# A change to a kernel

A Trainium2 kernel in raw Bass. Each change is traced through the code before it is run; then its result is given, and at the end why.

## The inputs

From the reference program:

~~~python
D_MODEL = 1024
BATCH = 1
SEQ = 256
DEPTH = 2
HEAD_DIM = 64
N_HEADS = D_MODEL // HEAD_DIM
N_HEADS_A = N_HEADS // 4
N_HEADS_B = N_HEADS // 4
N_HEADS_C = N_HEADS - N_HEADS_A - N_HEADS_B
WIDTH_A = N_HEADS_A * HEAD_DIM
WIDTH_B = N_HEADS_B * HEAD_DIM
WIDTH_C = N_HEADS_C * HEAD_DIM
DIFF_DIM = HEAD_DIM // 2
ROPE_THETA = 500000.0
ROPE_FRACTION = 4
Q_BLOCK = 128
MOBA_BLOCK = 256
MOBA_TOPK = 3
MOBA_Q_CHUNK = 32
DILATED_PATTERNS = ((128, 1), (512, 4), (2048, 16))
SW_BLOCK = 128
D_FF = ((8 * D_MODEL // 3 + 255) // 256) * 256
CONV_WIDTH = 3
EPS = 1e-6
NEG_INF = -1e30
DEPTH_2 = 1
SSM_WIDTH = D_MODEL // 2
SSM_GROUP = 16
SSM_GROUPS = SSM_WIDTH // SSM_GROUP
SSM_STATE = 64
DT_MIN = 1e-3
DT_MAX = 1e-1
ATTN_HEADS = 8
ATTN_KV_HEADS = 2
ATTN_WIDTH = ATTN_HEADS * HEAD_DIM
IDX_HEADS = 8
IDX_DIM = 32
TOPK_MAX = 256
ROPE_THETA_2 = 10000.0
NEG_BIG = -1e30
PEER_HEADS = 8
PEER_KEYS = 128
PEER_EXPERTS = PEER_KEYS * PEER_KEYS
PEER_KEY_DIM = 128
PEER_TOPK = 16
def setup_inputs(seed=0):
    out = dict(first_inputs(seed))
    for name, value in second_inputs(seed + 1).items():
        if name != "x":
            out[name + "_2"] = value
    return out
def setup_inputs(seed=0):
    import zlib
    import numpy as np
    out = dict(_drawn_inputs(seed))
    spreads = {}
    factors = {'a_re_2': 200.0,
     'norm_f_g_2': 22.961,
     'a_im_2': 32.4,
     'log_dt_2': 34.992,
     'b_re_2': 35.432,
     'b_im_2': 35.992,
     'c_re_2': 38.952,
     'c_im_2': 38.976}
    for name, (base, spread) in spreads.items():
        noise = np.random.default_rng([zlib.crc32(name.encode()), seed]).standard_normal(out[name].shape)
        drawn = base * np.exp(spread * noise) if base else spread * noise
        out[name] = __import__('jax').numpy.asarray(drawn.astype(out[name].dtype))
    for name, factor in factors.items():
        out[name] = (out[name] * factor).astype(out[name].dtype)
    return out
~~~

## The kernel

This version passes the check below. Parts that the changes do not touch are left out, as marked.

~~~python
import math
from contextlib import ExitStack
import numpy as np
import concourse.bass as bass
from concourse import mybir
F32 = mybir.dt.float32
F32R = mybir.dt.float32r
I32 = mybir.dt.int32
U32 = mybir.dt.uint32
BF16 = mybir.dt.bfloat16
ALU = mybir.AluOpType
ACTF = mybir.ActivationFunctionType
# ... lines 13 to 46 left out
    def wait_ge(self, signal, *events):
        if not events:
            value = signal.n
        elif self.counting:
            value = 0
        else:
            value = max(signal.values[ev] for ev in events)
        if value > self.met.get(signal.name, 0):
            self.met[signal.name] = value
            self.e.wait_ge(signal.sem, value)
# ... lines 57 to 68 left out
def program(nc, x_d, pos_d, consts_d, smalls_d, win_d, wout_d, wup_d, wdown_d, rows_d, wu_d, wqkv_d, wqk_d, wga_d, wsm_d,
            wglu_d, wsu_d, wau_d, wout2_d, wpq_d, keys_d, ut_d, vt_d, out_d, spill_d):
    with ExitStack() as ctx:
# ... lines 72 to 78 left out
        hw, sel_s = scoped(ctx, "hw", 2048), scoped(ctx, "sel_s", 2048)
# ... lines 80 to 123 left out
        pe_out, act_out, dve_out, pool_out = [signal(n) for n in ("pe_out", "act_out", "dve_out", "pool_out")]
# ... lines 125 to 163 left out
        held, halves_of, before, halved = [], [], {}, {}
# ... lines 165 to 238 left out
            return sml_s[:, c:c + n]
        def hT(k, cols):
            return hTh[:, k, cols], hTl[:, k, cols]
        iota = con(K_IOTA, 128)
        maskC = con(K_MC, 512).rearrange("p (t k) -> p t k", t=2)
        maskD = con(K_MD, 512).rearrange("p (t k) -> p t k", t=2)
        pos_i = stat(2).bitcast(I32)
        neghalf = stat(8)
        ss, ms, rstd, rstg, sqg = stat(4), stat(2), stat(2), stat(2), stat(2)
        iot = stat(16)
        iob = stat(64).bitcast(BF16)
        posf = stat(2)
        ang, ra, rb, rn = stat(24), stat(24), stat(24), stat(24)
        cosP, sinP = stat(24), stat(24)
        cosp = cosP.rearrange("p (t f) -> p t f", t=2)
        sinp = sinP.rearrange("p (t f) -> p t f", t=2)
        ldt, are, aim = sml(S_LDT, 16), sml(S_ARE, 16), sml(S_AIM, 16)
        dt_, xr, th, rr, fr = [stat(16) for _ in range(5)]
        sn, cn, sh, e1, kr, ki = [stat(16) for _ in range(6)]
        t16 = [stat(16) for _ in range(4)]
        lam = [stat(1) for _ in range(DEPTH)]
        lj, l1, l2 = stat(32), stat(1), stat(1)
        gd = [sml(S_GD + 64 * i, 64) for i in range(DEPTH)]
        mx, den, rden = stat(44), stat(44), stat(44)
        rlam = [stat(4) for _ in range(2)]
        m8 = stat(8)
        convs = [sml(S_CONV + 176 * L, 176).rearrange("p (n j) -> p n j", j=4) for L in range(DEPTH)]
        cb = [[att[:, 768 * s + 256 * j:768 * s + 256 * j + 256] for j in range(3)] for s in range(4)]
        ta = headtmp[:, 0:256].rearrange("p (h d) -> p h d", h=4)
        tb = headtmp[:, 256:512].rearrange("p (h d) -> p h d", h=4)
        NB = 4
        DIFF, DIL0, DIL1, CAUSAL = range(4)
        qk_cols = [768 * g + 128 * j for g in range(4) for j in range(4)]
        view = [qkv[:, :, 768 * g:768 * g + 512].rearrange("p t (u d) -> p t u d", d=32 if g == DIFF else 64) for g in range(4)]
        out_bank = {DIFF: (4, 7), DIL0: (4, 4), DIL1: (7, 7), CAUSAL: (4, 4)}
        maps1 = []
        for t in range(2):
            for u in range(8):
                o = 32 * (u % 4)
                maps1.append((t + 1, qkT[o:o + 32, u // 4, tcols(t)], qkT[o:o + 32, 2 + u // 4, 0:128 * t + 128],
                              [qkv[:, k, 512 + 64 * (u // 2):576 + 64 * (u // 2)] for k in range(2)],
                              maskC[:, t, 0:128 * t + 128], 32 ** -0.5, out_bank[DIFF][t], 64 * u, DIFF))
        for g in (DIL0, DIL1, CAUSAL):
            if g == CAUSAL:
                maps1 += [None] * NB
            for t in range(2):
                for h in range(4):
                    o = 64 * (h % 2)
                    maps1.append((t + 1, qkT[o:o + 64, 4 * g + h // 2, tcols(t)], qkT[o:o + 64, 4 * g + 2 + h // 2, 0:128 * t + 128],
                                  [qkv[:, k, 768 * g + 512 + 64 * h:768 * g + 576 + 64 * h] for k in range(2)],
                                  (maskC if g == CAUSAL else maskD)[:, t, 0:128 * t + 128], 0.125, out_bank[g][t], 256 * t + 64 * h, g))
        N_ATT = len(maps1)
        OPENING, L_EXPS = (0, 8, 10, 12, 13), (9, 11)
        STATES = (9, 10, 11)
        def held_by(maps, i):
            while i >= NB:
                i -= NB
                if maps[i]:
                    return i
            return None
        def score_bank(i):
            return i % 2 if i < 32 else 3 * (i % 2)
        def turn_bank(c):
            return 2 + c // 2 % 2 if c < 32 else 2
        def pair_of(maps, c):
            return [i for i in (c, c + 1) if 0 <= i < len(maps) and maps[i]]
        def turned_pair(maps, buf, c):
            n = 128 * maps[c][0]
            return [a.rearrange("p (i k) -> p i k", i=2)[:, :, 0:n] for a in
                    (buf[:, 2048 + 256 * (c % NB):2560 + 256 * (c % NB)], banks[turn_bank(c)][:, :])]
        att2 = tab_s[:, 0:3072]
        kk_s, ki_s = tab_s[:, 4096:4608], tab_s[:, 4608:4864]
        rel = [sel_s[:, 0:1024].rearrange("p (h s) -> p h s", h=8), tab_s[:, 0:2048].rearrange("p (h s) -> p h s", h=8)]
        sc = [sel_s[:, 1024 + 256 * t:1280 + 256 * t] for t in range(2)]
        mask2 = [sel_s[:, 1536 + 256 * t:1792 + 256 * t] for t in range(2)]
        ya = tab_s[:, 3072:4096].rearrange("p (t n) -> p t n", t=2)
        ropeQ_tmp = [gates[:, 0, 1024:1664], gates[:, 1, 1024:1664], tab_s[:, 0:640], tab_s[:, 4096:4736]]
        ropeI_tmp = [gates[:, 0, 1664:1952], gates[:, 1, 1664:1952], tab_s[:, 640:928], tab_s[:, 4736:5024]]
        FILL = [3, 3, 3, 3, 3, 2, 2, 2]
        N_ROPE, N_REL = 2, 7
# ... lines 319 to 325 stand in the diff
        Br = [ssb[:, 1024 + 512 * j:1536 + 512 * j].rearrange("p (n c) -> p n c", n=16) for j in range(2)]
        tmpb = ssb[:, 2048:2560].rearrange("p (n c) -> p n c", n=16)
        Cr, nCi = cw[:, 0:512], cw[:, 512:1024]
        nCr = gy[:, 2:4, :].rearrange("p i t -> p (i t)")
        prod, *turned_z = [a.rearrange("p (a b t) -> p a b t", a=2, b=2) for a in (ssb[:, 0:1024], ssb[:, 1024:2048], ssv[:, 512:1536])]
        w_in, z = [a.rearrange("p (a t) -> p a t", a=2) for a in (ssb[:, 2048:2560], ssv[:, 0:512])]
        dsk = sml(S_DSK, 4)
        kk2 = kk_s.rearrange("p (t h r d) -> p t h r d", t=2, h=2, r=2)
        ki4 = ki_s.rearrange("p (t r d) -> p t r d", t=2, r=4)
        srcs2 = [proj[:, :, 128 * j:128 * j + 128] for j in range(4)]
        srcs2 += [kk_s.rearrange("p (t c) -> p t c", t=2)[:, :, 128 * j:128 * j + 128] for j in range(2)]
        srcs2 += [proj[:, :, 768 + 128 * j:896 + 128 * j] for j in range(2)]
        srcs2 += [ki_s.rearrange("p (t c) -> p t c", t=2)]
        maps2 = []
        for t in range(2):
            for h in range(8):
                o = 64 * (h % 2)
                maps2.append((t + 1, qT2[o:o + 64, h // 2, tcols(t)], qT2[o:o + 64, 4 + h // 4, 0:128 * t + 128],
                              [proj[:, k, 640 + 64 * (h // 4):704 + 64 * (h // 4)] for k in range(2)],
                              mask2[t][:, 0:128 * t + 128], 0.125, 4 + t, 64 * h, t))
        H = H_s[:, :].rearrange("p (j t) -> p j t", j=128)
        R_AT = 16800
        assert R_AT >= K_W - 128 + S_W + 8192 + 6144
        r_at = [R_AT]
        def RT(n):
            r_at[0] += n
            assert r_at[0] <= 32768
            return H_s[:, r_at[0] - n:r_at[0]]
        pqT = RT(4096).rearrange("p (n t) -> p n t", n=16)
        S = RT(4096).rearrange("p (t n c) -> p t n c", t=2, n=16)
        v16 = RT(256).rearrange("p (n k) -> p n k", n=16)
        i16 = RT(256).bitcast(U32).rearrange("p (n k) -> p n k", n=16)
        if16 = RT(256).rearrange("p (n k) -> p n k", n=16)
        tops = RT(128).rearrange("p (h k) -> p h k", h=8)
        pos = RT(128).bitcast(U32).rearrange("p (h k) -> p h k", h=8)
        pa, pb = RT(128), RT(128)
        pau, pbu = RT(128).bitcast(U32), RT(128).bitcast(U32)
        gt = RT(128).rearrange("p (h k) -> p h k", h=8)
        zs = RT(8)
        sel = RT(256).rearrange("p (a n) -> p a n", a=2)
        cand = RT(2048).rearrange("p (h c) -> p h c", h=8)
        oh = RT(2048).rearrange("p (h k j) -> p h k j", h=8, k=16)
        selG, sel1, sel2 = [xs[:, 256 * j:256 * j + 256] for j in range(3)]
        oneh = [xs[:, 768 + 256 * j:1024 + 256 * j] for j in range(5)] + [oh_s[:, 256 * j:256 * j + 256] for j in range(4)]
        oneh = [a.rearrange("p (s n) -> p s n", s=2) for a in oneh]
        N_OH = len(oneh)
        def gate_bank(g):
            return (2, 3, 6, 7)[g % 4]
        def hid_bank(j):
            return (0, 1, 4, 5)[j % 4]
        def gated_before(j):
            return min(max(j - J_GATE, 0), N_GR)
        bank_of = {}
        def ps(*item):
            return banks[bank_of[item]][:, :]
        def parts(st, q0, q1):
            return [(k, n) for k, n in (((0, 2), (2, 2), (4, 4)) if st[0] in ("n", "f") else ((0, 4), (4, 4))) if 4 * q0 <= k < 4 * q1]
        def part_of(st, k):
            return max(k0 for k0, n in parts(st, 0, 2) if k0 <= k)
        def quad(bank, n=4):
            return bank[:, 0:n * 128].rearrange("p (k c) -> p k c", k=n)
        down_order = [(f, t) for f in range(NTILE - 4) for t in range(2)]
        down_order += [(f, t) for t in range(2) for f in range(NTILE - 4, NTILE)]
        att_steps = [[2 * (k - 7)] if k >= 7 else [] for k in range(24)]
        OUT_STEPS = [((34, ), ()), ((), ()), ((36, ), (38, )), ((40, ), (42, )), ((44, ), (46, )), ((), ()), ((), ()), ((), ())]
        OUT_TURNS = {0: (DIFF, DIL0), 1: (DIL1, ), 5: (CAUSAL, )}
        ROPES = {3: DIFF, 11: DIL0, 15: DIL1, 23: CAUSAL}
        QK_TURNS = {7: (0, 2), 13: (4, ), 14: (6, ), 17: (8, ), 18: (10, )}
        def sp(q):
            q.e.dma_start(x[:, 1, :], x_d[:, 1, :]).then_inc(x1_in.up("x"), 16)
            for i in range(n_units):
                j = held[i]
                if j is not None and plan[j][2]:
                    q.wait_ge(lo_out(j), ("lo", j))
                elif j is not None:
                    q.wait_ge(used_by(j), ("used", j))
                q.e.dma_start(raw_of(i), plan[i][0]).then_inc(slot_in[slot[i]].up(("raw", i)), 16)
            for t in range(2):
                q.wait_ge(dve_out, ("fin", t))
                q.e.dma_start(out_d[tcols(t), :], x[:, t, :]).then_inc(out_sent.up(("out", t)), 16)
            q.wait_ge(out_sent, ("out", 0), ("out", 1))
        def pe(p):
# ... lines 408 to 502 left out
            def run(gen):
                for _ in gen:
# ... lines 505 to 553 left out
            for L in range(DEPTH):
# ... lines 555 to 616 left out
                for k in range(24):
                    next(slabs)
# ... lines 619 to 658 left out
                acc = [[rot() for _ in range(2)] for _ in range(2)]
# ... lines 660 to 757 left out
            for m in range(8):
                for f in range(FILL[m]):
                    next(fill)
# ... lines 761 to 767 left out
            next(fill)
            next(fill)
# ... lines 770 to 809 left out
            for c in range(0, 20, 2):
                scores("d", maps2, c, sel_ready)
                weights_turned("d", maps2, att2, c - 2)
                weighted("d", maps2, att2, c - 4)
                if c in (10, 18):
                    emptied[4 + c // 18] = (dve_out, ("ya", c // 18))
                if c in C_GATES:
                    next(fill)
# ... lines 818 to 821 left out
                if c in C_WSU:
                    next(up)
# ... lines 824 to 860 left out
            def sel_turned(t):
# ... lines 862 to 864 left out
                for j, src in enumerate((gt.rearrange("p h k -> p (h k)"), sel[:, 0, :], sel[:, 1, :])):
                    m = p.e.transpose(banks[b][:, j * 128:(j + 1) * 128], src, ids[:, :])
                m.then_inc(pe_out.up(("sel", t)), 1)
# ... lines 868 to 905 left out
        def act(a):
# ... lines 907 to 1121 left out
            for m, f in [(m, f) for m in range(8) for f in range(FILL[m])]:
# ... lines 1123 to 1131 left out
                next(fill)
# ... lines 1133 to 1142 left out
            for c in range(0, 20, 2):
                if c == C_GLU:
                    for _ in fill:
                        pass
                for i in pair_of(maps2, c):
                    exps("d", maps2, att2, i)
                weights_copied("d", maps2, att2, c - 2)
# ... lines 1150 to 1179 left out
                    do(S[:, t, n:n + 4, :], quad(ps("S", t, n)), ACTF.Copy, ("S", t, n))
# ... lines 1181 to 1220 left out
        def dve(v):
# ... lines 1222 to 1424 left out
            for L in range(DEPTH):
# ... lines 1426 to 1456 left out
                def att_step(c):
# ... lines 1458 to 1463 left out
                    for _ in range(2):
                        for g in later:
                            next(g, None)
# ... lines 1467 to 1478 left out
                for k in range(24):
# ... lines 1480 to 1486 left out
                    if L == 0 and k in OPENING:
                        next(opening_, None)
                    qk_turned(QK_TURNS.get(k, ()))
                    stream(first["win", L] + k)
                    if L == 0 and k in STATES:
                        next(constants_, None)
# ... lines 1493 to 1529 left out
                for f in range(NTILE):
# ... lines 1531 to 1538 left out
                    if L == 0 and f >= 2:
                        next(constants_, None)
                tables = phase_tables(L)
                for f, t in down_order:
                    if f >= 3:
                        next(tables, None)
# ... lines 1545 to 1596 left out
                    v.wait_ge(pe_out, ("mm", "u", c))
                    copy(uT[:, c, :], ps("u", c)[:, 0:256], ("ev", "u", c), alone=True)
                stream(first["wu"] + c)
            v.wait_ge(pe_out, ("BT", 0))
            copy(BT[:, 0], quad(ps("BT", 0)), ("BT", 0), alone=True)
            fill = [first["wqkv"]]
            def projections(n):
                for _ in range(n):
                    stream(fill[0])
                    fill[0] += 1
            def skipped(n):
                i = n // 4
                v.wait_ge(pe_out, ("ys", n))
                stt(gy[:, i, :], uT[:, i, :], dsk[:, i:i + 1], ps("ys", i)[:, 0:256], ALU.mult, ALU.add, ("gy", i))
            def chosen():
                for t in range(2):
                    s_, m_ = sc[t][:, 0:128 * t + 128], mask2[t][:, 0:128 * t + 128]
                    for h in range(8):
                        r, wcol = rel[t][:, h, :], proj[:, t, 1056 + h:1057 + h]
                        v.wait_ge(act_out, ("rel", 4 * t + h % 4))
                        if h == 0:
                            ts(s_, r, wcol, None, ALU.mult, None)
                        else:
                            stt(s_, r, wcol, s_, ALU.mult, ALU.add)
                        if h % 2:
                            yield
                    stt(s_, s_, 0.0625, maskC[:, t, 0:128 * t + 128], ALU.mult, ALU.add)
                    for r in range(8):
                        v.wait_ge(dve_out)
                        v.e.max(m8, s_).then_inc(dve_out.up(), 1)
                        v.wait_ge(dve_out)
                        v.e.match_replace(s_, m8, s_, TAKEN).then_inc(dve_out.up(), 1)
                        yield
                    ts(m_, s_, -2e38, NEG, ALU.is_gt, ALU.mult)
                    tt(m_, m_, maskC[:, t, 0:128 * t + 128], ALU.add, ("sel", t))
            choice = chosen()
            def product(n):
                cs = tab_s[:, :].rearrange("p (a n t) -> p a n t", a=2, n=16)[:, :, n, :]
                csb = cs.unsqueeze(1).broadcast_to([128, 2, 2, 256])
                bv = ps("bu", n)[:, :].rearrange("p (a t) -> p a t", a=2)
                v.wait_ge(pe_out, ("bu", n))
                v.wait_ge(act_out, ("tab", 1), ("BT", 1))
                tt(prod, bv.unsqueeze(2).broadcast_to([128, 2, 2, 256]), csb, ALU.mult, ("prod", n))
            def products_summed(n):
                v.wait_ge(dve_out)
                tt(w_in[:, 0, :], prod[:, 0, 0, :], prod[:, 1, 1, :], ALU.add, ("w", n, 0), alone=True)
                tt(w_in[:, 1, :], prod[:, 1, 0, :], prod[:, 0, 1, :], ALU.subtract, ("w", n, 1), alone=True)
            def scanned(n):
                if n:
                    v.wait_ge(pool_out, ("prod", n - 1))
                for j in range(2):
                    v.wait_ge(dve_out, ("w", n, j))
                    v.e.tensor_tensor_scan(z[:, j, :], rr[:, n:n + 1].broadcast_to([128, 256]), w_in[:, j, :], 0.0, ALU.mult, ALU.add
                                           ).then_inc(dve_out.up(("z", n)), 1)
            product(0)
            for n in range(16):
                products_summed(n)
                scanned(n)
                if n < 15:
                    product(n + 1)
                if n % 4 == 1 and n > 1:
                    skipped(n - 2)
                if n == 2 * N_ROPE + 1:
                    cosA = con(K_CA, 64).rearrange("p (t f) -> p t f", t=2)
                    sinA = con(K_SA, 64).rearrange("p (t f) -> p t f", t=2)
                    v.wait_ge(act_out, ("ev", "wqkv", 1, 1))
                    rope(proj[:, :, 0:640].rearrange("p t (u d) -> p t u d", d=64), 32, cosA, sinA, ropeQ_tmp, "ropeQ")
                for _ in range(CHOICE.get(n, 0)):
                    next(choice)
            skipped(15)
            def gated_slab(tag, which, n, t):
                sl = gates[:, t, which * 1024 + n * 512:which * 1024 + (n + 1) * 512]
                v.wait_ge(pe_out, ("mm", tag, n, t))
                tt(sl, ps(tag, n, t)[:, :], sl, ALU.mult, ("ga" if which else "gs", n, t))
                if which:
                    s0 = gates[:, t, n * 512:(n + 1) * 512]
                    tt(s0, s0, sl, ALU.add, ("me", n, t))
            v.wait_ge(act_out, "gelu")
            for c in range(0, 20, 2):
                if c == 8:
# ... lines 1677 to 1686 stand in the diff
                        tt(gt2[:, 2 * n:2 * n + 2, :], gy[:, 2 * n:2 * n + 2, :], banks[7 - n][:, :].rearrange("p (c t) -> p c t", c=2), ALU.mult, ("glu", n))
                if c in (C_WSU[1] + 2, C_WSU[3] + 2):
                    for t in range(2):
                        gated_slab("wsu", 0, (c - C_WSU[1]) // 6, t)
                if c in (10, 18):
                    t = c // 18
                    r = rden[:, 8 * t:8 * t + 8]
                    v.wait_ge(act_out, ("ex", "d", 8 * t + 7))
                    reciprocal(r, den[:, 8 * t:8 * t + 8])
                    v.wait_ge(pe_out, ("pv", "d", 8 * t + 7))
                    tt(ya[:, t, :].rearrange("p (h d) -> p h d", h=8), banks[4 + t][:, :].rearrange("p (h d) -> p h d", h=8),
                       r.unsqueeze(2).broadcast_to([128, 8, 64]), ALU.mult, ("ya", t))
                if c == C_WAU:
                    gated_slab("wau", 1, 0, 0)
            gated_slab("wau", 1, 1, 0)
            gated_slab("wau", 1, 0, 1)
            turned("me", (0, ), 2)
            gated_slab("wau", 1, 1, 1)
            turned("me", (1, ), 2)
            to_norm(("f", 2), "wout2", first["wout2"], first["row", "f", 2], gates[:, :, 1024:2048], ("xa", 2))
            for c in range(16):
                if c % 2 == 0:
                    v.wait_ge(pe_out, ("mm", "pq", c))
                    copy(pqT[:, c, :], ps("pq", c)[:, 0:256], ("ev", "pq", c), alone=True)
                stream(first["wpq"] + c)
            for t in range(2):
                for n in (0, 8):
                    v.wait_ge(pe_out, ("S", t, n))
                    copy(S[:, t, n:n + 4, :], quad(ps("S", t, n)), ("S", t, n), alone=True)
            stream(first["keys"])
            stream(first["keys"] + 1)
            def top16(values, index, s_, ev=None):
                v.wait_ge(dve_out)
                v.e.max(values[:, 0:8], s_).then_inc(dve_out.up(), 1)
                v.wait_ge(dve_out)
                v.e.max_index(index[:, 0:8], values[:, 0:8], s_).then_inc(dve_out.up(), 1)
                v.wait_ge(dve_out)
                v.e.match_replace(s_, values[:, 0:8], s_, TAKEN).then_inc(dve_out.up(), 1)
                v.wait_ge(dve_out)
                v.e.max(values[:, 8:16], s_).then_inc(dve_out.up(), 1)
                v.wait_ge(dve_out)
                v.e.max_index(index[:, 8:16], values[:, 8:16], s_).then_inc(dve_out.up(), 1)
            def routing(t):
                v.wait_ge(act_out, ("S", t, 12))
                for n in range(16):
                    top16(v16[:, n, :], i16[:, n, :], S[:, t, n, :])
                    yield
                vv = v16.rearrange("p (h c) k -> p h c k", c=2)
                tt(cand.rearrange("p h (i j) -> p h i j", i=16), vv[:, :, 0, :].unsqueeze(3).broadcast_to([128, 8, 16, 16]),
                   vv[:, :, 1, :].unsqueeze(2).broadcast_to([128, 8, 16, 16]), ALU.add)
                for h in range(8):
                    top16(tops[:, h, :], pos[:, h, :], cand[:, h, :])
                    yield
                if t:
                    v.wait_ge(pe_out, ("sel", t - 1))
                tt(gt, tops, tops[:, :, 0:1].broadcast_to([128, 8, 16]), ALU.subtract, ("top", t))
                posf_ = pos.rearrange("p h k -> p (h k)")
                ts(pau, posf_, 4, None, ALU.logical_shift_right, None)
                ts(pbu, posf_, 15, None, ALU.bitwise_and, None)
                copy(pa, pau)
                copy(pb, pbu)
                copy(if16, i16)
                yield
                ifv = if16.rearrange("p (h c) k -> p h c k", c=2)
                for c, pp in ((0, pa), (1, pb)):
                    tt(oh, pp.rearrange("p (h k) -> p h k", h=8).unsqueeze(3).broadcast_to([128, 8, 16, 16]),
                       iot.unsqueeze(1).unsqueeze(1).broadcast_to([128, 8, 16, 16]), ALU.is_equal)
                    yield
                    tt(oh, oh, ifv[:, :, c, :].unsqueeze(2).broadcast_to([128, 8, 16, 16]), ALU.mult)
                    reduce_sum(sel[:, c, :].rearrange("p (h k) -> p h k", h=8), oh)
                    yield
                v.wait_ge(act_out, ("gt", t))
                reduce_sum(zs, gt)
                reciprocal(zs, zs)
                tt(gt, gt, zs.unsqueeze(2).broadcast_to([128, 8, 16]), ALU.mult, ("picked", t))
            def sel_turned(t):
                bank = banks[2 + t]
                v.wait_ge(pe_out, ("sel", t))
                v.wait_ge(spilled, "spill")
                copy(sel1[:, tcols(t)], bank[:, 128:256])
# ... lines 1767 to 1788 left out
            for j in range(128):
                if j in J_SEL:
                    for _ in steps:
# ... lines 1792 to 1795 left out
                next(steps, None)
                if j % 5 == 4:
                    next(steps, None)
# ... lines 1799 to 1828 left out
        def pool(g):
# ... lines 1830 to 1926 left out
            def projections(n):
                for _ in range(n):
# ... lines 1929 to 1943 left out
            for _ in range(25):
# ... lines 1945 to 1972 left out
        def _(e):
            sp(Engine(e, False))
        @block.scalar
        def _(e):
            act(Engine(e, False))
        @block.vector
        def _(e):
            dve(Engine(e, False))
        @block.tensor
        def _(e):
            pe(Engine(e, False))
        @block.gpsimd
        def _(e):
# ... lines 1986 to 2088 left out
~~~

## The check

Each version is built for the chip and then run in the instruction-level simulator with its race detector on. The run must end, and the outputs must be finite and agree with the reference within bounds. A version can fail by a data race, a semaphore race, a deadlock, NaN or inf, wrong values, a read of memory that it has not written, or a refusal by the build. The simulator fills memory that was never written with NaN and refuses most reads of bytes that still belong to an earlier tile.

## Change 1, to the kernel above

~~~diff
--- before.py
+++ after.py
@@ -319,7 +319,7 @@
         Q_TURNS = {(3, 0): (8, 6), (3, 1): (0, 2), (4, 0): (4, )}
         idx_of = [(t, h) for t in range(2) for h in range(4)]
         IDX = {(4, 0): 0, (4, 1): 2, (5, 0): 4, (5, 1): 6}
-        CHOICE = {8: 2, 9: 4, 10: 3, 11: 3, 12: 3, 13: 3, 14: 3, 15: 3}
+        CHOICE = {8: 2, 9: 3, 10: 3, 11: 2, 12: 2, 13: 2, 14: 2, 15: 2}
         C_GATES, C_GLU, C_WSU, C_WAU = (0, 2), 4, (6, 8, 12, 14), 16
         gt2 = ssb[:, 0:1024].rearrange("p (c t) -> p c t", c=4)
         Bb = [ssb[:, 512 * j:512 * j + 512].rearrange("p (n c) -> p n c", n=16) for j in range(2)]
@@ -1677,10 +1677,11 @@
                     for _ in choice:
                         pass
                 for i in pair_of(maps2, c):
+                    v.wait_ge(dve_out, ("sel", maps2[i][8]))
                     masked("d", maps2, att2, i)
                 weights_copied("d", maps2, att2, c - 2)
-                if c < 8:
-                    next(choice, None)
+                for _ in range((2, 2, 1, 1, 0, 0, 0, 0, 0, 0)[c // 2]):
+                    next(choice)
                 if c == C_GLU + 2:
                     for n in range(2):
                         v.wait_ge(act_out, ("glu", n))
~~~

### Trace

1. Hunk by hunk.
   - Hunk 1: `CHOICE` sums to 18 instead of 24 (2,3,3,2,2,2,2,2). It paces DVE's `choice`, touching `sc`, `mask2`, `rel`, `m8`.
   - Hunk 2a: DVE waits on `dve_out` for `("sel", maps2[i][8])` before `masked`.
   - Hunk 2b: the pulls become 2,2,1,1 for c = 0,2,4,6, by `next(choice)` without a default.

2. Yields of `chosen`. Per t, `if h % 2: yield` gives 4 and `for r in range(8)` gives 8, so 12 per t and 24 in all. Pull 13 emits mask 0 with `("sel", 0)`, then heads 0 and 1 of t=1. Pulls 14 to 16 finish the heads of t=1. Pull 17 does the 0.0625 `stt` and round 0, and pull 24 does round 7. The 25th pull emits `("sel", 1)` and ends the generator.

3. Running totals. Before, after n=8..15: 2,6,9,12,15,18,21,24. Now: 2,5,8,10,12,14,16,18. `("sel", 0)` moves from n=12 to n=13. In the attention loop the totals are 20, 22, 23, 24 after c=0,2,4,6. Could a bare `next` raise StopIteration? The 24th pull still yields, and later entries are 0, so it cannot. At c=8, `for _ in choice: pass` performs the 25th resumption before `masked` of maps 8 and 9.

4. New wait operand. The maps2 tuple is (t+1, q, k, values, mask, 0.125, bank, column, t), so index 8 is t. Maps 0..7 name `("sel", 0)`, emitted at n=13. Maps 8..15 name `("sel", 1)`, emitted at the top of c=8. Both increments precede their wait in DVE order, so DVE cannot wait on its own future. `pair_of` at c=16 and 18 returns nothing. `wait_ge` takes the position from `signal.values`, or zero while counting, so shifted counts are recomputed by name.

5. Does att2 overwrite live data? `att2` is `tab_s[:, 0:3072]`, and `rel[1]` is `tab_s[:, 0:2048]`. The first `masked` now runs with more of `chosen` unfinished. The last read of `rel[1]` is h=7 of t=1, in pull 16 at n=15. Pulls 17 and 18 also run at n=15, and round 0 issues `v.wait_ge(dve_out)` without events, i.e. up to every increment so far. All `rel[1]` reads have completed before any att2 write. Rounds 2..7, run at c=0..6, touch only `sc[1]` and `m8`.

6. Overlap in `sel_s`. `sc[1]` is columns 1280:1536, `mask2[0]` is 1536:1792 and `mask2[1]` is 1792:2048. While t=0 maps read `mask2[0]`, the rounds write `sc[1]`; the later mask write goes to `mask2[1]`. These are disjoint. `mask2[1]` is first read at c=8, after the new wait on `("sel", 1)`. The Trainium skill's Vector page says the DRAIN does not make a same-engine read-after-write safe; the added wait supplies the semaphore here.

7. Interleaving with `m8`. Each round waits for all DVE increments before `max` and again before `match_replace`. No generator is suspended between those two instructions; the yield follows both. The printed attention code uses no `m8` elsewhere. `s_` persists across yields untouched.

8. Deadlock across engines. PE calls `scores("d", maps2, c, sel_ready)`. If map 0's scores required `("sel", 1)`, the passing version would already stop: there the 25th pull followed `masked` of maps 0 and 1. For a per-t readiness, PE at c=8 needs `("sel", 1)`; DVE reaches it after c=6, whose `weights_copied(c - 2)` handles pair 4. PE issued the turns of pair 4 in its own c=6 step, before scores 8, so no cycle forms. The definition of `sel_ready` is left out; a need for `("sel", 1)` at maps 2..7 would be a different case, and nothing printed shows one.

9. Earlier side. Waits on `("rel", 4t + h%4)` are now reached at the same time or later than before, never sooner. Pulls inside the attention loop need only `dve_out`, since all heads are finished. The delayed `("sel", 0)` crosses the product and scan work around n=12 and 13 and `skipped(11)`; no printed producer for that work waits on it.

10. The glu multiply at c=6 and `gated_slab("wsu", ...)` at c=10 use `gt2`, `gates` and their banks, none in `sel_s`. No DVE instruction has been added or lost, and the arithmetic of the selection is identical, so values and increment totals stay.

11. Weighing. The riskiest access is `masked` writing att2 over `rel[1]` with selection unfinished, closed by round 0's `v.wait_ge(dve_out)` in pull 17. The mask 1 read is closed by draining at c=8 plus the new wait. The remaining doubt is the unseen `sel_ready`. The forecast is a pass.

Verdict before the run: it passes the check (chance of passing: 87 in 100).

### Result

The version passed the check. It also gave the right result on a Trainium2 chip.

## Why change 1 passed

A near version failed with a data race:

~~~text
RaceCondition: Single-core race (core 0)
READ(sel_s) without proper synchronization with prior op WRITE(sel_s) which is DVE instruction #1001, but this READ is only synchronized with DVE instructions through #1000.
Prior Instruction I-5775 : DVE TensorTensor wait:S[dve_out]>=784 out=[dt.float32@sel_s_set+1792:[[2048, 128], [1, 256]]] in=[dt.float32@sel_s_set+1792:[[2048, 128], [1, 256]], dt.float32@con_set+384:[[1612, 128], [1, 256]]] op=AluOpType.add  update:S[dve_out]++1
[cut]
~~~

From that version to this one:

~~~diff
--- before.py
+++ after.py
@@ -1678,4 +1678,5 @@
                         pass
                 for i in pair_of(maps2, c):
+                    v.wait_ge(dve_out, ("sel", maps2[i][8]))
                     masked("d", maps2, att2, i)
                 weights_copied("d", maps2, att2, c - 2)
~~~

The weakest place is the top of c = 8. There `for _ in choice: pass` performs the generator's 25th resumption, whose last instruction is `tt(m_, m_, maskC..., ALU.add, ("sel", t))` on `mask2[1]`, columns 1792 to 2047 of `sel_s`. `masked` for map 8 follows at once on the same engine. The added `v.wait_ge(dve_out, ("sel", maps2[i][8]))` makes DVE wait for that add.

The near version lacks only this line. Its message names exactly that add as the prior write: DVE #1001, output at offset 1792 and 256 wide, while the read is synchronized only through #1000. The message does not print the reader; it is likely `masked` of map 8.

In the earlier kernel `CHOICE` summed to 24, so the 25th resumption came after `masked` of maps 0 and 1 at c = 0. Maps 8 and 9 were reached four steps later, likely behind some later `dve_out` wait in helpers that are left out.

The deciding rule is in the Trainium skill's Vector page: the DRAIN does not make a same-engine read-after-write safe. The message enforces the same rule. `rel[1]` under `att2` is protected separately, by round 0's `v.wait_ge(dve_out)` in pull 17.

The trace in hindsight. The forecast was right. Steps 4 and 6 decided it: `("sel", 1)` is emitted at the top of c = 8 and waited for before `mask2[1]` is read.

Step 5 is false in "in pull 16 at n=15": the totals 2, 5, 8, 10, 12, 14, 16, 18 put pull 16 at n = 14; only pulls 17 and 18 run at n = 15. Its conclusion stands.

Step 10 is false in "No DVE instruction has been added or lost": the new line adds at least one wait instruction, while compute instructions and increments are unchanged.

Step 8 rested on the left-out `sel_ready`; the pass settles that no deadlock follows. Step 5 also assumed the body of `masked`, which is left out.

To carry over. To carry over: when paced generator work is deferred so that its last write lands directly before a read on the same Vector queue, check that a semaphore wait that covers that write, or an explicit drain, stands before the read, since queue order alone does not cover it.
